# A change to a kernel

A Trainium2 kernel in raw Bass. Each change is traced through the code before it is run; then its result is given, and at the end why.

## The inputs

From the reference program:

~~~python
D_MODEL = 1024
BATCH = 1
SEQ = 256
DEPTH = 1
GRID_W = 64
CTX_LEN = 256
HG_HEADS = 4
HG_DK = 128
HG_DV = 128
GLA_HEADS = 4
GLA_DK = 64
GLA_DV = 128
GLA_GATE_RANK = 16
GLA_GATE_NORM = 16.0
HG_KW = HG_HEADS * HG_DK
HG_VW = HG_HEADS * HG_DV
GLA_KW = GLA_HEADS * GLA_DK
GLA_VW = GLA_HEADS * GLA_DV
D_MIX = HG_VW + GLA_VW
CHUNK = 64
PEER_HEADS = 8
PEER_NKEYS = 128
PEER_EXPERTS = PEER_NKEYS * PEER_NKEYS
PEER_DQ = 256
PEER_TOPK = 16
PEER_BLOCK = 128
ALPHA = (2.0 * DEPTH) ** 0.25
BETA = (8.0 * DEPTH) ** -0.25
EPS = 1e-6
LB_FLOOR = 1e-30
IN_SPLITS = (HG_KW, HG_KW, HG_KW, HG_VW, HG_VW, GLA_KW, GLA_KW, GLA_VW, GLA_VW, GLA_GATE_RANK, GLA_GATE_RANK)
D_IN = sum(IN_SPLITS)
IN_SPLIT_POINTS = [int(p) for p in np.cumsum(IN_SPLITS)[:-1]]
DEPTH_2 = 2
Q_BLOCK = 128
D_MIX_2 = D_MODEL
LRU_WIDTH = D_MIX_2 // 2
LRU_BLOCKS = 8
LRU_BLOCK_W = LRU_WIDTH // LRU_BLOCKS
CONV_W = 4
RG_C = 8.0
ATTN_WIDTH = D_MIX_2 - LRU_WIDTH
DIFF_HEADS = 4
DIFF_DH = DIFF_VDIM // 2
def setup_inputs(seed=0):
    out = dict(first_inputs(seed))
    for name, value in second_inputs(seed + 1).items():
        if name != "x":
            out[name + "_2"] = value
    return out
def setup_inputs(seed=0):
    import zlib
    import numpy as np
    out = dict(_drawn_inputs(seed))
    spreads = {}
    factors = {'ctx': 3.005,
     'c_ctx': 3.117,
     'b_ada': 3.127,
     'b_gk': 8.0,
     'hg_norm': 8.0,
     'gla_norm': 8.0,
     'ln1_g_2': 3.965,
     'ln2_g_2': 2.983,
     'gate_a_b_2': 8.0,
     'gate_x_b_2': 8.0,
     'lam_q1_2': 8.0,
     'lam_k1_2': 4.793,
     'lam_k2_2': 3.232,
     'subln_g_2': 8.0,
     'final_g_2': 2.889}
    for name, (base, spread) in spreads.items():
        noise = np.random.default_rng([zlib.crc32(name.encode()), seed]).standard_normal(out[name].shape)
        drawn = base * np.exp(spread * noise) if base else spread * noise
        out[name] = __import__('jax').numpy.asarray(drawn.astype(out[name].dtype))
    for name, factor in factors.items():
        out[name] = (out[name] * factor).astype(out[name].dtype)
    return out
~~~

## The kernel

This version passes the check below. Parts that the changes do not touch are left out, as marked.

~~~python
from contextlib import ExitStack
import numpy as np
import concourse.bass as bass
from concourse import mybir
F32 = mybir.dt.float32
I32 = mybir.dt.int32
U32 = mybir.dt.uint32
ALU = mybir.AluOpType
ACT = mybir.ActivationFunctionType
AX = mybir.AxisListType
P = 128
D = 1024
C = D // P
# ... lines 14 to 16 left out
U = 4
# ... lines 18 to 34 left out
DEPTH_2 = 2
# ... lines 36 to 50 left out
    at, out = 0, {}
# ... lines 52 to 55 left out
COLS, NVEC = column_map()
# ... lines 57 to 59 left out
        self.sem = sem
        self.base = 0
    def at(self, k):
        return self.base + k
    def passed(self, k):
        self.base += k
class Steps:
    def __init__(self, eng, count, start=0):
        self.eng, self.count, self.k, self.start = eng, count, 0, start
# ... lines 69 to 72 left out
class Core:
    def __init__(self, nc, ctx):
        self.nc, self.ctx = nc, ctx
        self.counts = {}
        self.bank = [ctx.enter_context(nc.psum_tensor(f"bank{i}", [P, 512], F32)) for i in range(8)]
        self.slot = [ctx.enter_context(nc.sbuf_tensor(f"slot{u}", [P, C, P], F32)) for u in range(U)]
        self.landed = [self.count(f"tile_landed_{u}") for u in range(U)]
# ... lines 80 to 82 left out
    def sb(self, ctx, name, shape, dt=F32):
        return ctx.enter_context(self.nc.sbuf_tensor(name, shape, dt))
    def count(self, name):
        if name not in self.counts:
            self.counts[name] = Count(self.ctx.enter_context(self.nc.semaphore(name)))
        return self.counts[name]
    def load_tile(self, sp, u, tile):
        sp.dma_start(self.slot[u][:].rearrange("p c m -> p (c m)"), tile).then_inc(self.landed[u].sem, 16)
def project(core, tiles, T, products, evacuate, next_tiles, engine="vector", done="tiles_out"):
    nc = core.nc
    used, free = core.tiles_used, core.bank_free
    rounds = T // U
    with nc.Block() as block:
        @block.sync
        def _(sp):
            if rounds > 1:
                with sp.Fori(1, rounds) as i:
                    for u in range(U):
                        sp.wait_ge(used.sem, used.at(1 - U) + i * U + u)
                        core.load_tile(sp, u, tiles(i * U + u))
            for u in range(U):
                sp.wait_ge(used.sem, used.at(T - U + u + 1))
                if next_tiles is not None:
                    core.load_tile(sp, u, next_tiles(u))
        @block.tensor
        def _(pe):
            with pe.Fori(0, rounds) as i:
                for u in range(U):
                    pe.wait_ge(core.landed[u].sem, core.landed[u].at(16) + i * 16)
                    pe.wait_ge(free.sem, free.at(u + 1) + i * U)
                    products(pe, i * U + u, u).then_inc(used.sem, 1)
# ... lines 114 to 133 left out
def norm(core, x, n, out, centre, groups, xc, sq):
# ... lines 135 to 137 left out
    scaled, shifted, own = core.count("scaled"), core.count("shifted"), core.count("norm_vector_steps")
    mean, var, std, rstd = core.bank[4], core.bank[5], core.std, core.rstd
    src = xc if centre else x
    n_scaled = C * len(groups)
    with nc.Block() as block:
        @block.tensor
        def _(pe):
            if centre:
                for c in range(C):
                    last = nc.tensor.matmul(mean[:, 0:n], core.avg[:], x[:, c, 0:n], start=(c == 0), stop=(c == C - 1))
                last.then_inc(mean_ready.sem, 1)
            for c in range(C):
                pe.wait_ge(squared.sem, squared.at(c + 1))
                last = nc.tensor.matmul(var[:, 0:n], core.avg[:], sq[:, c, 0:n], start=(c == 0), stop=(c == C - 1))
            last.then_inc(var_ready.sem, 1)
# ... lines 153 to 169 left out
        def _(act):
            for c in range(C):
                if centre:
                    act.wait_ge(centred.sem, centred.at(c + 1))
                nc.scalar.activation(sq[:, c, 0:n], src[:, c, 0:n], ACT.Square).then_inc(squared.sem, 1)
            act.wait_ge(var_ready.sem, var_ready.at(1))
            nc.scalar.activation(std[:, 0:n], var[:, 0:n], ACT.Sqrt, bias=core.col("eps", 0)).then_inc(std_ready.sem, 1)
            k = 0
            for lo, hi, gain, shift in groups:
                for c in range(C):
                    k += 1
                    if shift is not None:
                        act.wait_ge(scaled.sem, scaled.at(k))
                        nc.scalar.activation(out[:, c, lo:hi], out[:, c, lo:hi], ACT.Identity, bias=shift[:, c:c + 1])\
                            .then_inc(shifted.sem, 1)
    mean_ready.passed(1 if centre else 0)
    centred.passed(C if centre else 0)
    squared.passed(C)
    var_ready.passed(1)
    std_ready.passed(1)
# ... lines 190 to 236 stand in the diff
    soft, ls_ready, diff, keyed = (core.count(x) for x in ("softplus_ready", "log_sigmoid_ready", "key_log_ready", "keys_ready"))
    bound, lse = core.count("bounds_ready"), core.count("excess_ready")
    zf = z[:].rearrange("p s t n -> p (s t n)")
    tf = zt[:].rearrange("p s t n -> p (s t n)")
    lf = la[:].rearrange("p s t n -> p (s t n)")
# ... lines 242 to 245 left out
    with nc.Block() as block:
# ... lines 247 to 276 left out
        def _(act):
# ... lines 278 to 285 left out
            nc.scalar.activation(tf, tf, ACT.Ln, bias=one).then_inc(soft.sem, 1)
# ... lines 287 to 296 left out
            nc.scalar.activation(tf, tf, ACT.Ln, bias=one).then_inc(lse.sem, 1)
# ... lines 298 to 301 left out
def kernel_program(nc, a):
    with ExitStack() as ctx:
        core = Core(nc, ctx)
        vec = core.sb(ctx, "vec", [P, NVEC])
        const = core.sb(ctx, "const", [P, N_CONST, P])
        core.avg = core.sb(ctx, "avg", [P, P])
        core.avg_head = core.sb(ctx, "avg_head", [P, P])
        core.std = core.sb(ctx, "std", [P, L])
        core.rstd = core.sb(ctx, "rstd", [P, L])
        core.zeros = core.sb(ctx, "zeros", [P, 512])
        core.vcols = lambda name: vec[:, COLS[name][0]:COLS[name][0] + COLS[name][1]]
        core.col = lambda name, j: vec[:, COLS[name][0] + j:COLS[name][0] + j + 1]
        core.ident = const[:, 0, :]
        core.rot = const[:, 1, :]
        core.iota = const[:, 2, :]
        core.sel = const[:, 3:3 + EXPERTS, :]
        core.before = const[:, 3 + EXPERTS, :]
        core.x1 = core.sb(ctx, "x1", [P, C, N])
# ... lines 320 to 326 stand in the diff
def start(core, a, vec, const):
    nc = core.nc
    loaded, filled = core.count("start_loaded"), core.count("start_filled")
    with nc.Block() as block:
        @block.sync
        def _(sp):
            sp.dma_start(vec[:], a["vec"]).then_inc(loaded.sem, 16)
            for u in range(U):
                core.load_tile(sp, u, a["w_ada"][u])
            sp.dma_start(const[:], a["const"].rearrange("b p n -> p b n")).then_inc(loaded.sem, 16)
            sp.wait_ge(loaded.sem, 32)
        @block.vector
        def _(dve):
            nc.vector.memset(core.avg[:], 1.0 / D).then_inc(filled.sem, 1)
            nc.vector.memset(core.avg_head[:], 1.0 / P).then_inc(filled.sem, 1)
            nc.vector.memset(core.zeros[:], 0.0).then_inc(filled.sem, 1)
            dve.wait_ge(filled.sem, 3)
            dve.sem_inc(core.bank_free.sem, U)
            dve.sem_inc(core.pair_free.sem, 2)
# ... lines 346 to 354 left out
        sb = lambda name, shape, dt=F32: core.sb(ctx, name, shape, dt)
# ... lines 356 to 392 left out
def add_residual(core, a, w, moving, x, out, tmp, gate, next_tiles, load_x=None, alpha=None):
    nc = core.nc
    own = core.count("residual_gated")
# ... lines 396 to 400 left out
            def _(sp):
                sp.dma_start(x[:], load_x).then_inc(loaded.sem, 16)
                sp.wait_ge(loaded.sem, loaded.at(16))
        loaded.passed(16)
    def evacuate(dve, t, u):
        nc.vector.tensor_scalar(tmp[:, u, :], core.bank[u][:, 0:N], gate(t), None, ALU.mult).then_inc(own.sem, 1)
        dve.wait_ge(own.sem, base + t + 1)
        return nc.vector.scalar_tensor_tensor(out[:, bass.ds(t, 1), :], x[:, bass.ds(t, 1), :],
                                              1.0 if alpha is None else alpha,
                                              tmp[:, u:u + 1, :], ALU.mult, ALU.add)
    project(core, lambda t: a[w][t], C, feature_products(core, moving, 0, N), evacuate, next_tiles)
    own.passed(C)
def mixer_inputs(core, a, x, s2, z, v_a, v_b, lat, k_f, k_b, q):
# ... lines 414 to 421 stand in the diff
        loaded = core.count("mixer_loaded")
        with nc.Block() as block:
            @block.sync
            def _(sp):
                sp.dma_start(x[:], a["x"]).then_inc(loaded.sem, 16)
# ... lines 427 to 453 stand in the diff
        h = x
        def to_z(dve, t, u):
            return nc.vector.tensor_copy(s2[:, bass.ds(t, 1), :], core.bank[u][:, :].rearrange("p (o n) -> p o n", o=1))
        zz = s2
        project(core, lambda t: a["w_in"][t], 8, feature_products(core, h, 0, L), to_z, lambda u: a["w_in"][8 + u])
        own = core.count("inputs_spread")
        with nc.Block() as block:
            @block.vector
            def _(dve):
                for d in range(2):
                    for s in range(2):
                        nc.vector.tensor_copy(z[:, s, 6 * d:6 * d + 4, :], zz[:, 4 * d:4 * d + 4, s * NC:s * NC + N])\
                            .then_inc(own.sem, 1)
# ... lines 467 to 472 left out
            def _(dve):
                for k in (k_f, k_b):
                    nc.vector.tensor_copy(k[:, 0, 4:6, :], s2[:, 0:2, 0:NC]).then_inc(own.sem, 1)
                    for j in range(2):
                        nc.vector.tensor_copy(as_grid(k[:, 1, 4 + j:5 + j, :]), swap_grid(s2[:, j:j + 1, NC:L])).then_inc(own.sem, 1)
                for j in range(2):
                    nc.vector.tensor_scalar(as_grid(q[:, 4 + j:5 + j, :]), swap_grid(s2[:, 2 + j:3 + j, NC:L]), 0.125, None, ALU.mult)\
                        .then_inc(own.sem, 1)
# ... lines 481 to 499 left out
        with nc.Block() as block:
# ... lines 501 to 513 left out
            def _(dve):
# ... lines 515 to 520 left out
                for d in range(2):
                    for j in range(2):
                        dve.wait_ge(gated.sem, gated.at(2 * d + j + 1))
                        for s in range(2):
                            nc.vector.tensor_scalar(z[:, s, 6 * d + 4 + j, :], core.bank[4 + 2 * d + j][:, s * NC:s * NC + N],
                                                    core.col("b_gk", 2 * d + j), None, ALU.add).then_inc(own.sem, 1)
# ... lines 527 to 530 left out
            def _(act):
                nc.scalar.activation(q[:, 0:4, :], lat[:, 0:4, :], ACT.Copy).then_inc(core.count("queries_copied").sem, 1)
# ... lines 533 to 538 left out
def running_sums(core, la, b):
    nc = core.nc
    with ExitStack() as ctx:
        keep = core.sb(ctx, "keep", [P, 6 * N])
        filled, summed = core.count("keep_filled"), core.count("sums_ready")
        with nc.Block() as block:
            @block.vector
            def _(dve):
# ... lines 547 to 550 left out
                for s in range(2):
                    src = la[:, s, 0:6, :].rearrange("p t n -> p (t n)")
                    dst = b[:, s, 0:6, :].rearrange("p t n -> p (t n)")
                    nc.vector.tensor_tensor_scan(dst, keep[:], src, 0.0, ALU.mult, ALU.add).then_inc(summed.sem, 1)
                    src = la[:, s, 6:12, :].rearrange("p t n -> p (t n)")
                    dst = b[:, s, 6:12, :].rearrange("p t n -> p (t n)")
                    nc.vector.tensor_tensor_scan(dst[:, ::-1], keep[:], src[:, ::-1], 0.0, ALU.mult, ALU.add).then_inc(summed.sem, 1)
# ... lines 558 to 561 left out
    sb = lambda name, shape, dt=F32: core.sb(ctx, name, shape, dt)
# ... lines 563 to 618 left out
        def _(act):
            for d in range(2):
                for s in range(2):
                    act.wait_ge(gaps.sem, gaps.at(4 * d + 2 * s + 2))
                    nc.scalar.activation(end[:, s, d, :, :], end[:, s, d, :, :], ACT.Exp)
                    nc.scalar.activation(kd[:, s, 6 * d:6 * d + 6, :], kd[:, s, 6 * d:6 * d + 6, :], ACT.Exp).then_inc(decays.sem, 1)
# ... lines 625 to 658 left out
    sb = lambda name, shape, dt=F32: core.sb(ctx, name, shape, dt)
# ... lines 660 to 676 left out
        def _(sp):
            sp.dma_start(mask[:], a["mask"].rearrange("l p n -> p l n")).then_inc(loaded.sem, 16)
            sp.wait_ge(loaded.sem, loaded.at(16))
# ... lines 680 to 722 left out
        def _(act):
            for l in range(LEVELS):
                h, w = 1 << l, l % 2
                act.wait_ge(gaps.sem, gaps.at(2 * l + 2))
                for f, side, sign in ((df, 1, 1.0), (df, 0, -1.0), (db, 0, 1.0), (db, 1, -1.0)):
                    v = halves(f[:, w], h)[:, :, side, :]
                    nc.scalar.activation(v, v, ACT.Exp, scale=sign).then_inc(factors.sem, 1)
# ... lines 730 to 748 left out
def mixer_outputs(core, q, b, st, v_a, v_b, scores, o, la):
# ... lines 750 to 752 left out
    with nc.Block() as block:
        @block.scalar
        def _(act):
            for d in range(2):
                nc.scalar.activation(qd[:, d], b[:, 1, 6 * d:6 * d + 6, :], ACT.Exp).then_inc(decay.sem, 1)
        @block.vector
        def _(dve):
# ... lines 760 to 762 left out
            for g in range(4):
                dve.wait_ge(made.sem, made.at(g + 1))
                src = core.bank[g][:, :].rearrange("p (h n) -> p h n", n=N)
# ... lines 766 to 791 left out
def head_norms(core, ctx, o, lat, mix):
# ... lines 793 to 795 left out
    squared, meant, rooted, own, gated = (core.count(x) for x in ("head_squared", "head_mean", "head_root", "head_vector_steps", "head_gates"))
    with nc.Block() as block:
        @block.scalar
        def _(act):
            nc.scalar.activation(sg[:], lat[:, 4:12, :], ACT.Silu).then_inc(gated.sem, 1)
            for g in range(4):
                nc.scalar.activation(sq[:, 2 * g:2 * g + 2, :], o[:, 2 * g:2 * g + 2, :], ACT.Square).then_inc(squared.sem, 1)
            for g in range(4):
                act.wait_ge(meant.sem, meant.at(g + 1))
                nc.scalar.activation(sq[:, 2 * g:2 * g + 2, :], core.bank[g][:, :].rearrange("p (h n) -> p h n", n=N), ACT.Sqrt,
                                     bias=core.col("eps", 0)).then_inc(rooted.sem, 1)
        @block.tensor
        def _(pe):
            for g in range(4):
                pe.wait_ge(squared.sem, squared.at(g + 1))
                nc.tensor.matmul(core.bank[g][:, :], core.avg_head[:], sq[:, 2 * g:2 * g + 2, :].rearrange("p h n -> p (h n)"),
                                 start=True, stop=True).then_inc(meant.sem, 1)
# ... lines 813 to 826 left out
def retrieval(core, a):
    nc = core.nc
    with ExitStack() as ctx:
        sb = lambda name, shape, dt=F32: core.sb(ctx, name, shape, dt)
# ... lines 831 to 851 left out
        own = core.count("retrieved")
        with nc.Block() as block:
            @block.vector
            def _(dve):
                for c in range(C):
                    nc.vector.tensor_scalar(y[:, c, :], y[:, c, :], core.mod[:, 40 + c, 0:1], None, ALU.mult).then_inc(own.sem, 1)
                dve.wait_ge(own.sem, own.at(C))
                nc.vector.scalar_tensor_tensor(pre[:], core.x1[:], ALPHA, y[:], ALU.mult, ALU.add).then_inc(own.sem, 1)
        own.passed(C + 1)
        norm(core, pre, N, core.x1, True, [(0, N, core.vcols("ln_gamma1"), core.vcols("ln_beta1"))], xc, y)
def choose(core, a, qt, tt, picked):
    nc = core.nc
    with ExitStack() as ctx:
        sb = lambda name, shape, dt=F32: core.sb(ctx, f"{name}_{tt}", shape, dt)
# ... lines 866 to 880 left out
        loaded, scored, own, expd, ready, turned, kept = (
            core.count(x) for x in ("keys_loaded", "keys_scored", "choose_vector_steps", "choice_exp", "choice_ready",
                                    "choice_turned", "choice_kept"))
        with nc.Block() as block:
            @block.sync
            def _(sp):
                sp.dma_start(keys[:], a["keys"]).then_inc(loaded.sem, 16)
                sp.wait_ge(loaded.sem, loaded.at(16))
# ... lines 889 to 902 left out
            def _(dve):
# ... lines 904 to 930 left out
                nc.vector.tensor_tensor(out[:, 2], top[:], top[:, :, 0:1].broadcast_to([P, HEADS, TOPK]), ALU.subtract).then_inc(ready.sem, 1)
# ... lines 932 to 950 left out
            def _(act):
                act.wait_ge(ready.sem, ready.at(1))
                nc.scalar.activation(out[:, 2], out[:, 2], ACT.Exp).then_inc(expd.sem, 1)
# ... lines 954 to 961 left out
def spread_weights(core, ctx, picked, weights):
    nc = core.nc
    B = 4
# ... lines 965 to 967 left out
    rounds = N // (2 * B)
    iota_b = core.iota.rearrange("p (o n) -> p o n", o=1).broadcast_to([P, B, P])
    with nc.Block() as block:
        @block.vector
        def _(dve):
            dve.sem_inc(made.sem, 2)
            with dve.Fori(0, rounds) as i:
                for w in range(2):
                    t0 = i * (2 * B) + w * B
                    dve.wait_ge(made.sem, made.at(w + 1) + i * 2)
                    for j in range(B):
                        nc.vector.tensor_scalar(one_a[:, w, j, :], core.iota, picked[:, 0, bass.ds(t0 + j, 1)], None, ALU.is_equal)\
                            .then_inc(marked.sem, 1)
                        nc.vector.tensor_scalar(one_b[:, w, j, :], core.iota, picked[:, 1, bass.ds(t0 + j, 1)],
                                                picked[:, 2, bass.ds(t0 + j, 1)], ALU.is_equal, ALU.mult).then_inc(marked.sem, 1)
        @block.scalar
        def _(act):
            with act.Fori(0, rounds) as i:
                for w in range(2):
                    act.wait_ge(made.sem, made.at(2 + w + 1) + i * 2)
                    nc.scalar.activation(weights[:, bass.ds(i * (2 * B) + w * B, B), :], core.bank[w][:, :].rearrange("p (b n) -> p b n", n=P),
                                         ACT.Copy).then_inc(kept.sem, 1)
        @block.tensor
        def _(pe):
            pe.sem_inc(kept.sem, 2)
            with pe.Fori(0, rounds) as i:
                for w in range(2):
                    pe.wait_ge(marked.sem, marked.at(2 * B * (w + 1)) + i * (4 * B))
                    pe.wait_ge(kept.sem, kept.at(w + 1) + i * 2)
                    for j in range(B):
                        last = nc.tensor.matmul(core.bank[w][:, j * P:j * P + P], one_b[:, w, j, :], one_a[:, w, j, :], start=True, stop=True)
                    last.then_inc(made.sem, 1)
    marked.passed(2 * N)
    made.passed(2 * rounds + 2)
    kept.passed(2 * rounds + 2)
def zero_banks(core, pe, banks):
    for b in banks:
        core.nc.tensor.matmul(core.bank[b][:, :], core.zeros[:, 0:P], core.zeros[:, :], start=True, stop=False, skip_group_check=True)
def add_products(core, slot, moving, stop=False):
    for m in range(C):
        last = core.nc.tensor.matmul(core.bank[4 + m // 2][:, (m % 2) * N:(m % 2) * N + N], core.slot[slot][:, m, :], moving,
                                     start=False, stop=stop, skip_group_check=True)
    return last
def experts(core, ctx, a, weights, y):
    nc = core.nc
# ... lines 1013 to 1035 stand in the diff
        @block.tensor
        def _(pe):
            def dot(u, w):
# ... lines 1039 to 1055 stand in the diff
            dot(1, 1)
            wait_landed(pe, 2, k)
            pe.wait_ge(weighed.sem, weighed.at(2 * k + 1))
            add_products(core, 2, act_w[:, 0, :]).then_inc(used.sem, 1)
            wait_landed(pe, 3, k)
            pe.wait_ge(weighed.sem, weighed.at(2 * k + 2))
            add_products(core, 3, act_w[:, 1, :], stop=True).then_inc(used.sem, 1)
        @block.scalar
        def _(act):
            act.sem_inc(geled.sem, 1)
            act.wait_ge(used.sem, used.at(1))
            nc.scalar.activation(act_g[:, 0, :], core.bank[0][:, 0:N], ACT.Gelu_apprx_tanh).then_inc(geled.sem, 1)
            act.wait_ge(used.sem, used.at(2))
            nc.scalar.activation(act_g[:, 1, :], core.bank[1][:, 0:N], ACT.Gelu_apprx_tanh).then_inc(geled.sem, 1)
            with act.Fori(1, pairs) as i:
                for w in range(2):
                    act.wait_ge(used.sem, used.at(2 * w) + i * 4)
                    act.wait_ge(weighed.sem, weighed.at(w - 1) + i * 2)
                    nc.scalar.activation(act_g[:, w, :], core.bank[w][:, 0:N], ACT.Gelu_apprx_tanh).then_inc(geled.sem, 1)
        @block.vector
        def _(dve):
            def weigh(i, w):
                nc.vector.tensor_tensor(act_w[:, w, :], act_g[:, w, :],
                                        weights[:, :, bass.ds(i * 2 + w, 1)].rearrange("p t o -> p (t o)"), ALU.mult).then_inc(weighed.sem, 1)
            for w in range(2):
                dve.wait_ge(geled.sem, geled.at(w + 2))
                weigh(0, w)
            with dve.Fori(1, pairs) as i:
                for w in range(2):
# ... lines 1085 to 1090 stand in the diff
                    .then_inc(read.sem, 1)
# ... lines 1092 to 1098 stand in the diff
    with ExitStack() as ctx:
        sb = lambda name, shape, dt=F32: core.sb(ctx, name, shape, dt)
        cos = sb("cos", [P, N])
        sin = sb("sin", [P, N])
        hide = sb("hide", [P, 2, N])
        lam = sb("lam", [P, DEPTH_2, 1])
        gain = sb("gain", [P, DEPTH_2, 2, C])
        positions(core, a, cos, sin, hide, lam, gain)
        x = core.x1
        for l in range(DEPTH_2):
            m = lambda s, l=l: core.mod2[:, 48 * l + 8 * s:48 * l + 8 * s + 8, 0]
# ... lines 1110 to 1151 left out
            def _(sp):
                sp.dma_start(a["out"], core.h[:]).then_inc(stored.sem, 16)
                sp.wait_ge(stored.sem, 16)
# ... lines 1155 to 1160 left out
def positions(core, a, cos, sin, hide, lam, gain):
    nc = core.nc
    with ExitStack() as ctx:
        sb = lambda name, shape, dt=F32: core.sb(ctx, name, shape, dt)
# ... lines 1165 to 1176 left out
        loaded, own, angle, done = core.count("positions_loaded"), core.count("positions_vector_steps"), core.count("angles_ready"), core.count("sines_ready")
        with nc.Block() as block:
            @block.sync
            def _(sp):
                sp.dma_start(row[:], a["pos"].rearrange("(o n) -> o n", o=1).broadcast_to([P, N])).then_inc(loaded.sem, 16)
                sp.dma_start(col[:], a["pos_cols"]).then_inc(loaded.sem, 16)
                sp.dma_start(lv[:], a["lam_rows"].broadcast_to([P, DEPTH_2, 4, DH])).then_inc(loaded.sem, 16)
                sp.wait_ge(loaded.sem, loaded.at(48))
            @block.vector
            def _(dve):
# ... lines 1187 to 1204 left out
                for l in range(DEPTH_2):
                    pairs = lv[:, l].rearrange("p (k two) d -> p k two d", two=2)
                    ins = nc.vector.tensor_tensor(lp[:, 2 * l:2 * l + 2, :], pairs[:, :, 0, :], pairs[:, :, 1, :], ALU.mult)
                steps.then(ins)
                nc.vector.tensor_reduce(ls[:], lp[:], AX.X, ALU.add).then_inc(angle.sem, 1)
# ... lines 1210 to 1215 left out
                dve.wait_ge(done.sem, done.at(3))
# ... lines 1217 to 1221 left out
            def _(act):
                act.wait_ge(angle.sem, angle.at(1))
                nc.scalar.activation(sin[:], ang[:], ACT.Sin).then_inc(done.sem, 1)
                nc.scalar.activation(turns[:], ang[:], ACT.Abs).then_inc(done.sem, 1)
                act.wait_ge(done.sem, done.at(2))
                act.wait_ge(angle.sem, angle.at(2))
                nc.scalar.activation(ls[:], ls[:], ACT.Exp).then_inc(done.sem, 1)
                nc.scalar.activation(cos[:], turns[:], ACT.Sin, scale=-1.0, bias=core.col("halfpi", 0)).then_inc(done.sem, 1)
# ... lines 1230 to 1235 left out
def linear_recurrence(core, ctx, a, l, z, mix):
    nc = core.nc
    sb = lambda name, shape, dt=F32: core.sb(ctx, f"{name}_{l}", shape, dt)
    T = 4
# ... lines 1240 to 1247 left out
    loaded, conved, made, gated, own, act_s, v_s = (core.count(x) for x in (
        "lru_loaded", "conv_ready", "lru_products", "lru_gates", "lru_vector_steps", "lru_scalar_steps", "lru_logs_ready"))
    lamc = core.vcols(f"lru_lambda{l}")
    with nc.Block() as block:
        @block.sync
        def _(sp):
            sp.dma_start(wg[:], a["lru_gates"][l]).then_inc(loaded.sem, 16)
            sp.wait_ge(loaded.sem, loaded.at(16))
# ... lines 1256 to 1287 left out
        def _(pe):
            pe.wait_ge(loaded.sem, loaded.at(16))
            pe.wait_ge(conved.sem, conved.at(1))
            for w in range(2):
                for t in range(T):
                    nc.tensor.matmul(core.bank[2 * w + t // 2][:, (t % 2) * N:(t % 2) * N + N], wg[:, w, t, :], conv[:, t, :],
                                     start=True, stop=True).then_inc(made.sem, 1)
        @block.scalar
        def _(act):
# ... lines 1297 to 1300 left out
            for w, (out, bias) in enumerate(((r, f"gate_a_b{l}"), (i_, f"gate_x_b{l}"))):
                for t in range(T):
                    act.wait_ge(made.sem, made.at(4 * w + t // 2 * 2 + 2))
                    nc.scalar.activation(out[:, t, :], core.bank[2 * w + t // 2][:, (t % 2) * N:(t % 2) * N + N], ACT.Sigmoid,
                                         bias=core.col(bias, t)).then_inc(gated.sem, 1)
# ... lines 1306 to 1313 left out
def attention(core, ctx, a, l, z, v, mix, cos, sin, hide, lam):
    nc = core.nc
    sb = lambda name, shape, dt=F32: core.sb(ctx, f"{name}_{l}", shape, dt)
# ... lines 1317 to 1324 left out
    own, turned, roped, scored, shifted, expd, mixed, flipped, flip_kept, made, copied, squared, meant, rooted = (
        core.count(x) for x in ("att_vector_steps", "half_turned", "roped", "att_scored", "att_shifted", "att_exp", "att_mixed",
                                "att_flipped", "flip_kept", "att_made", "att_copied", "att_squared", "att_mean", "att_root"))
    with nc.Block() as block:
# ... lines 1329 to 1400 left out
        def _(act):
# ... lines 1402 to 1407 left out
            for g in range(2):
                act.wait_ge(meant.sem, meant.at(g + 1))
                nc.scalar.activation(sq[:, 2 * g:2 * g + 2, :], core.bank[6 + g][:, :].rearrange("p (h n) -> p h n", n=N), ACT.Sqrt,
                                     bias=core.col("eps", 0)).then_inc(rooted.sem, 1)
# ... lines 1412 to 1414 left out
def route(core, a, r):
    nc = core.nc
    with ExitStack() as ctx:
        sb = lambda name, shape, dt=F32: core.sb(ctx, name, shape, dt)
# ... lines 1419 to 1434 left out
        ones = sb("route_ones", [P, P])
        shares, place_rows, place_cols, first, table, ht = (r[k] for k in ("shares", "place_rows", "place_cols", "first", "table", "ht"))
        loaded, scored, own, expd, ready, turned, kept, spread, copied, ranked, flipped, flips = (core.count(x) for x in (
# ... lines 1438 to 1441 left out
            def _(sp):
                sp.dma_start(rw[:], a["router"]).then_inc(loaded.sem, 16)
                sp.wait_ge(loaded.sem, loaded.at(16))
# ... lines 1445 to 1533 left out
            def _(act):
                for q in range(4):
                    act.wait_ge(flipped.sem, flipped.at(q + 1))
                    nc.scalar.activation(ht[:, q // 2, 512 * (q % 2):512 * (q % 2) + 512], core.bank[4 + q][:, :], ACT.Copy).then_inc(flips.sem, 1)
                act.wait_ge(ready.sem, ready.at(1))
                nc.scalar.activation(e[:], e[:], ACT.Exp).then_inc(expd.sem, 1)
# ... lines 1540 to 1542 left out
def feed_forward(core, ctx, gu, down, hid, next_tiles, x, gate):
    nc = core.nc
    sg = core.sb(ctx, "silu", [P, 2, N])
    used, free = core.tiles_used, core.pair_free
    silued, ready, read = core.count("ffn_silu"), core.count("ffn_hidden"), core.count("ffn_read")
# ... lines 1548 to 1583 left out
        def _(act):
            with act.Fori(0, R1) as i:
                for w in range(2):
                    act.wait_ge(used.sem, used.at(2 * w + 1) + i * U)
                    nc.scalar.activation(sg[:, w, :], core.bank[2 * w][:, 0:N], ACT.Silu).then_inc(silued.sem, 1)
# ... lines 1589 to 1609 left out
def routed_feed_forward(core, ctx, a, x, gate):
    nc = core.nc
    sb = lambda name, shape, dt=F32: core.sb(ctx, name, shape, dt)
# ... lines 1613 to 1624 left out
    used, free = core.tiles_used, core.pair_free
    silued, ready = core.count("ffn_silu"), core.count("ffn_hidden")
    picks, gathered, xg_ready, backs, y_kept, scattered, added, offs = (core.count(n) for n in (
        "picks_ready", "tokens_gathered", "gathered_copied", "backs_ready", "outputs_kept", "outputs_scattered", "outputs_added",
        "place_offset"))
    own = core.count("round_vector_steps")
# ... lines 1631 to 1633 left out
    T = U * R
# ... lines 1635 to 1639 left out
    with nc.Block() as block:
# ... lines 1641 to 1655 left out
        def _(pe):
# ... lines 1657 to 1666 left out
            with pe.Fori(0, n_rounds(pe)) as k:
                with pe.Fori(0, R1) as i:
                    pe.wait_ge(xg_ready.sem, xg_ready.at(2) + k * 2)
                    for u in range(U):
                        pe.wait_ge(core.landed[u].sem, core.landed[u].at(16) + k * (16 * R) + i * 16)
# ... lines 1672 to 1676 left out
                for t in range(FT):
                    u = t % U
                    pe.wait_ge(core.landed[u].sem, core.landed[u].at(16 * (R1 + t // U + 1)) + k * (16 * R))
# ... lines 1680 to 1687 left out
                for s in range(4):
                    if s < 2:
                        pe.wait_ge(xg_ready.sem, xg_ready.at(2 + s + 1) + k * 2)
                    else:
                        pe.wait_ge(added.sem, added.at(2 * (s - 1)) + k * C)
# ... lines 1693 to 1697 left out
        def _(act):
# ... lines 1699 to 1704 left out
            with act.Fori(0, n_rounds(act)) as k:
                with act.Fori(0, R1) as i:
                    for w in range(2):
                        act.wait_ge(used.sem, used.at(2 * w + 1) + k * T + i * U)
                        nc.scalar.activation(sg[:, w, :], core.bank[2 * w][:, 0:M], ACT.Silu).then_inc(silued.sem, 1)
# ... lines 1710 to 1714 left out
        def _(dve):
# ... lines 1716 to 1722 left out
            with dve.Fori(0, n_rounds(dve)) as k:
# ... lines 1724 to 1726 left out
                nc.vector.tensor_tensor(off[:], core.col("partition", 0), first[:, bass.ds(k, 1)], ALU.add).then_inc(offs.sem, 1)
# ... lines 1728 to 1731 left out
                with dve.Fori(0, R1) as i:
                    for w in range(2):
                        dve.wait_ge(silued.sem, silued.at(w + 1) + k * FT + i * 2)
# ... lines 1735 to 1738 left out
                        dve.sem_inc(ready.sem, 1)
                for s in range(4):
                    dve.wait_ge(scattered.sem, scattered.at(s + 1) + k * 4)
                    for j in range(2):
                        m = 2 * s + j
                        nc.vector.scalar_tensor_tensor(x[:, m, :], core.bank[6 + s % 2][:, j * N:j * N + N], gate[:, m:m + 1], x[:, m, :],
                                                       ALU.mult, ALU.add).then_inc(added.sem, 1)
def as_columns(v):
    return np.ascontiguousarray(v.reshape(-1, P).T)
def as_tiles(w):
    k, m = w.shape
    return np.ascontiguousarray(w.reshape(k // P, P, m // P, P).transpose(2, 1, 0, 3)).reshape(m // P, P, k)
# ... lines 1751 to 1770 left out
def lay_out(x, c, ctx, c_ctx, w_ada, b_ada, w_in, w_gk2, b_gk, hg_lower_bounds, hg_norm, gla_norm,
# ... lines 1772 to 1781 left out
        at, n = COLS[name]
# ... lines 1783 to 1795 left out
    half = np.arange(P) % (DH // 2)
    put("inv_freq", (np.float32(10000.0) ** (-(2 * half).astype(np.float32) / np.float32(DH)))[:, None])
    put("one", 1.0)
    put("eps", EPS)
    put("halfpi", TWO_PI / 4)
    put("partition", np.arange(P, dtype=np.float32)[:, None])
    for l in range(DEPTH_2):
        for name, v in (("ada_b", ada_b_2), ("ln1_g", ln1_g_2), ("ln2_g", ln2_g_2), ("conv_w", conv_w_2), ("conv_b", conv_b_2),
                        ("gate_a_b", gate_a_b_2), ("gate_x_b", gate_x_b_2), ("lru_lambda", lru_lambda_2), ("subln_g", subln_g_2)):
# ... lines 1805 to 1811 stand in the diff
    hq, hff, hfb, hi, hg, gq, gk, gv, gg = (w[:, at[i]:at[i + 1]] for i in range(9))
    a["w_in"] = as_tiles(np.concatenate([hff, hfb, gk, gq, hq, hg, gg, hi, gv], axis=1))
    a["w_rank"] = np.ascontiguousarray(w[:, at[9]:at[11]].reshape(C, P, 32).transpose(1, 0, 2))
    a["w_gk2"] = np.ascontiguousarray(w_gk2[0].transpose(1, 0, 2))
    a["w_out"] = as_tiles(w_out[0])
    a["w_query"] = as_tiles(peer_w_query[0])
    a["keys"] = np.ascontiguousarray(peer_sub_keys[0].transpose(2, 0, 1))
    a["peer_u"] = np.ascontiguousarray(peer_u[0].reshape(P, P, C, P).transpose(0, 3, 2, 1)).reshape(P, P, D)
    a["peer_v"] = peer_v[0].reshape(P, P, D)
    a["w_in_2"] = np.concatenate([as_tiles(w_in_2[l]) for l in range(DEPTH_2)])
# ... lines 1822 to 1824 left out
        for w_, src in enumerate((gate_a_w_2, gate_x_w_2)):
# ... lines 1826 to 1851 left out
~~~

## The check

Each version is built for the chip and then run in the instruction-level simulator with its race detector on. The run must end, and the outputs must be finite and agree with the reference within bounds. A version can fail by a data race, a semaphore race, a deadlock, NaN or inf, wrong values, a read of memory that it has not written, or a refusal by the build. The simulator fills memory that was never written with NaN and refuses most reads of bytes that still belong to an earlier tile.

## Change 1, to the kernel above

~~~diff
--- before.py
+++ after.py
@@ -190,47 +190,91 @@
     own.passed(1)
     scaled.passed(n_scaled)
     shifted.passed(sum(C for g in groups if g[3] is not None))
-def modulation(core, tiles, T, lhs_cols, n, bias, out, next_tiles):
+def modulation(core, a):
     nc = core.nc
     used = core.tiles_used
-    rounds = T // U
-    added = core.count("modulation_added")
-    with nc.Block() as block:
-        @block.sync
-        def _(sp):
-            with sp.Fori(1, rounds) as i:
+    S = 6
+    summed, column, added, silued, own = (core.count(n) for n in ("mod_rows_summed", "mod_columns_made", "mod_added", "vector_silu", "mod_vector_steps"))
+    with ExitStack() as ctx:
+        cs = core.sb(ctx, "cs", [P, C, 2])
+        acc = core.sb(ctx, "acc", [P, 2, 2, D])
+        ones = core.sb(ctx, "ones_col", [P, 2])
+        with nc.Block() as block:
+            @block.sync
+            def _(sp):
+                with sp.Fori(1, S * C // U) as i:
+                    for u in range(U):
+                        sp.wait_ge(used.sem, used.at(1 - U) + i * U + u)
+                        core.load_tile(sp, u, a["w_ada"][i * U + u])
                 for u in range(U):
-                    sp.wait_ge(used.sem, used.at(1 - U) + i * U + u)
-                    core.load_tile(sp, u, tiles(i * U + u))
-            for u in range(U):
-                sp.wait_ge(used.sem, used.at(T - U + u + 1))
-                core.load_tile(sp, u, next_tiles(u))
-        @block.tensor
-        def _(pe):
-            with pe.Fori(0, rounds) as i:
-                for u in range(U):
-                    pe.wait_ge(core.landed[u].sem, core.landed[u].at(16) + i * 16)
+                    sp.wait_ge(used.sem, used.at(S * C - U + u + 1))
+                    core.load_tile(sp, u, a["w_in"][u])
+            @block.scalar
+            def _(act):
+                nc.scalar.activation(cs[:].rearrange("p c n -> p (c n)"), core.vcols("c"), ACT.Silu).then_inc(silued.sem, 1)
+                nc.scalar.activation(core.c2s[:].rearrange("p c n -> p (c n)"), core.vcols("c_2"), ACT.Silu).then_inc(silued.sem, 1)
+            def round_(dve, i, vectors, s0):
+                k = 0
+                for w in range(2):
+                    if not isinstance(i, int):
+                        dve.wait_ge(column.sem, column.at(w + 1) + i * 2 - 2)
                     for c in range(C):
-                        last = nc.tensor.matmul(core.bank[0][:, bass.ds((i * U + u) * n, n)], core.slot[u][:, c, :],
-                                                lhs_cols[:, c, 0:n], start=(c == 0), stop=(c == C - 1))
-                    last.then_inc(used.sem, 1)
-        @block.vector
-        def _(dve):
-            dve.wait_ge(used.sem, used.at(T))
-            nc.vector.tensor_tensor(out[:, :, :], core.bank[0][:, 0:T * n].rearrange("p (t n) -> p t n", n=n),
-                                    bias, ALU.add).then_inc(added.sem, 1)
-    used.passed(T)
-    added.passed(1)
+                        t = w * C + c
+                        dve.wait_ge(core.landed[t % U].sem, core.landed[t % U].at(16 * (t // U + 1)) + i * (16 * 4))
+                        src = core.slot[t % U][:].rearrange("p c m -> p (c m)")
+                        for j in range(vectors):
+                            if c > 0:
+                                dve.wait_ge(own.sem, own.at(s0 + k - vectors + 1) + i * (16 * vectors))
+                            if c == 0:
+                                ins = nc.vector.tensor_scalar(acc[:, w, j, :], src, cs[:, c, j:j + 1], None, ALU.mult)
+                            else:
+                                ins = nc.vector.scalar_tensor_tensor(acc[:, w, j, :], src, cs[:, c, j:j + 1], acc[:, w, j, :], ALU.mult, ALU.add)
+                            ins.then_inc(own.sem, 1)
+                            k += 1
+                        dve.wait_ge(own.sem, own.at(s0 + k) + i * (16 * vectors))
+                        dve.sem_inc(used.sem, 1)
+                    dve.sem_inc(summed.sem, 1)
+            @block.vector
+            def _(dve):
+                nc.vector.memset(ones[:], 1.0).then_inc(added.sem, 1)
+                dve.wait_ge(silued.sem, silued.at(1))
+                round_(dve, 0, 2, 0)
+                with dve.Fori(1, S // 2) as i:
+                    round_(dve, i, 1, 16)
+                dve.wait_ge(column.sem, column.at(S))
+                nc.vector.tensor_tensor(core.mod[:, 0:16, :], core.bank[0][:, 0:32].rearrange("p (t n) -> p t n", n=2),
+                                        core.vcols("b_ada")[:, 0:16].rearrange("p (t n) -> p t n", n=1).broadcast_to([P, 16, 2]), ALU.add)\
+                    .then_inc(added.sem, 1)
+                nc.vector.tensor_tensor(core.mod[:, 16:48, 0], core.bank[1][:, 0:32], core.vcols("b_ada")[:, 16:48], ALU.add)\
+                    .then_inc(added.sem, 1)
+                dve.wait_ge(added.sem, added.at(3))
+                nc.vector.tensor_scalar(core.mod[:, 8:16, :], core.mod[:, 8:16, :], 1.0, None, ALU.add).then_inc(added.sem, 1)
+                nc.vector.tensor_scalar(core.mod[:, 32:40, :], core.mod[:, 32:40, :], 1.0, None, ALU.add).then_inc(added.sem, 1)
+            @block.tensor
+            def _(pe):
+                pe.wait_ge(added.sem, added.at(1))
+                for w in range(2):
+                    pe.wait_ge(summed.sem, summed.at(w + 1))
+                    for m in range(C):
+                        for j in range(2):
+                            t = 2 * (w * C + m) + j
+                            last = nc.tensor.matmul(core.bank[0][:, t:t + 1], acc[:, w, j, m * P:m * P + P], ones[:, 0:1], start=True, stop=True)
+                    last.then_inc(column.sem, 1)
+                with pe.Fori(1, S // 2) as i:
+                    for w in range(2):
+                        pe.wait_ge(summed.sem, summed.at(w + 1) + i * 2)
+                        for m in range(C):
+                            last = nc.tensor.matmul(core.bank[1][:, bass.ds((i - 1) * (2 * C) + w * C + m, 1)], acc[:, w, 0, m * P:m * P + P], ones[:, 0:1],
+                                                    start=True, stop=True)
+                        last.then_inc(column.sem, 1)
+    used.passed(S * C)
+    silued.passed(2)
+    summed.passed(S)
+    column.passed(S)
+    added.passed(5)
+    own.passed(32 + 32)
     for u in range(U):
-        core.landed[u].passed(16 * rounds)
-def silu_vector(core, x, out):
-    nc = core.nc
-    done = core.count("vector_silu")
-    with nc.Block() as block:
-        @block.scalar
-        def _(act):
-            nc.scalar.activation(out, x, ACT.Silu).then_inc(done.sem, 1)
-    done.passed(1)
+        core.landed[u].passed(16 * S * C // U)
 def gates(core, z, la, k_f, k_b, zt, lb):
     nc = core.nc
     own_a, own_v = core.count("gates_scalar_steps"), core.count("gates_vector_steps")
@@ -320,7 +364,9 @@
         core.mod = core.sb(ctx, "mod", [P, 48, 2])
         core.mod2 = core.sb(ctx, "mod2", [P, DEPTH_2 * 48, 1])
         core.h = core.sb(ctx, "h", [P, C, N])
+        core.c2s = core.sb(ctx, "c2s", [P, C, 1])
         start(core, a, vec, const)
+        modulation(core, a)
         first_mixer(core, a)
         retrieval(core, a)
         second_block(core, a)
@@ -414,8 +460,6 @@
     nc = core.nc
     with ExitStack() as ctx:
         sb = lambda name, shape, dt=F32: core.sb(ctx, name, shape, dt)
-        cs = sb("cs", [P, C, 2])
-        c2s = sb("c2s", [P, C, 1])
         rank_w = sb("rank_w", [P, C, 32])
         gk2 = sb("gk2", [16, 2, 256])
         rank = sb("rank", [16, 2, L])
@@ -427,27 +471,7 @@
                 sp.dma_start(rank_w[:], a["w_rank"]).then_inc(loaded.sem, 16)
                 sp.dma_start(gk2[:], a["w_gk2"]).then_inc(loaded.sem, 16)
                 sp.wait_ge(loaded.sem, loaded.at(48))
-            @block.scalar
-            def _(act):
-                done = core.count("vector_silu")
-                nc.scalar.activation(cs[:].rearrange("p c n -> p (c n)"), core.vcols("c"), ACT.Silu).then_inc(done.sem, 1)
-                nc.scalar.activation(c2s[:].rearrange("p c n -> p (c n)"), core.vcols("c_2"), ACT.Silu).then_inc(done.sem, 1)
         loaded.passed(48)
-        core.count("vector_silu").passed(2)
-        bias = core.vcols("b_ada").rearrange("p (t n) -> p t n", n=1).broadcast_to([P, 48, 2])
-        modulation(core, lambda t: a["w_ada"][t], 48, cs, 2, bias, core.mod, lambda u: a["ada_w_2"][u])
-        o0 = COLS["ada_b0"][0]
-        mb = sb("mb", [P, DEPTH_2 * 48, 1])
-        copied = core.count("mod_copied")
-        with nc.Block() as block:
-            @block.vector
-            def _(dve):
-                for l in range(DEPTH_2):
-                    nc.vector.tensor_copy(mb[:, 48 * l:48 * l + 48, 0], core.vcols(f"ada_b{l}")).then_inc(copied.sem, 1)
-                nc.vector.tensor_scalar(core.mod[:, 8:16, :], core.mod[:, 8:16, :], 1.0, None, ALU.add).then_inc(copied.sem, 1)
-                nc.vector.tensor_scalar(core.mod[:, 32:40, :], core.mod[:, 32:40, :], 1.0, None, ALU.add).then_inc(copied.sem, 1)
-        copied.passed(4)
-        modulation(core, lambda t: a["ada_w_2"][t], DEPTH_2 * 48, c2s, 1, mb[:], core.mod2, lambda u: a["w_in"][u])
         gain = [core.mod[:, 8:16, j] for j in range(2)]
         shift = [core.mod[:, 0:8, j] for j in range(2)]
         norm(core, x, L, x, True, [(0, NC, gain[1], shift[1]), (NC, L, gain[0], shift[0])], x, s2)
@@ -1013,23 +1037,38 @@
     T = P
     act_g = core.sb(ctx, "act_g", [P, 2, N])
     act_w = core.sb(ctx, "act_w", [P, 2, N])
+    side = core.sb(ctx, "side", [P, 2, C, P])
     used = core.tiles_used
-    dots, geled, weighed, read = core.count("expert_dots"), core.count("expert_gelu"), core.count("expert_weighed"), core.count("expert_sums")
+    geled, weighed, read = core.count("expert_gelu"), core.count("expert_weighed"), core.count("expert_sums")
+    side_landed = [core.count(f"ada_landed_{w}") for w in range(2)]
+    side_used, side_added = core.count("ada_used"), core.count("ada_added")
     pairs = T // 2
+    SIDE = DEPTH_2 * 48
+    side_rounds = SIDE // 2
+    ada = a["ada_w_2"]
     def wait_landed(pe, u, k):
         pe.wait_ge(core.landed[u].sem, core.landed[u].at(16) + k * 16)
+    def load_side(sp, w, tile):
+        sp.dma_start(side[:, w].rearrange("p c m -> p (c m)"), tile).then_inc(side_landed[w].sem, 16)
     with nc.Block() as block:
         @block.sync
         def _(sp):
-            def refill(i, last):
+            def refill(i, last, with_side):
                 order = (a["peer_v"][i * 2 - 1], a["peer_u"][i * 2 + 1], a["peer_v"][i * 2],
                          a["peer_v"][i * 2 + 1] if last else a["peer_u"][i * 2 + 2])
                 for u, tile in enumerate(order):
                     sp.wait_ge(used.sem, used.at(u - 3) + i * 4)
                     core.load_tile(sp, u, tile)
-            with sp.Fori(1, pairs - 1) as i:
-                refill(i, False)
-            refill(pairs - 1, True)
+                    if with_side and u % 2:
+                        sp.wait_ge(side_used.sem, side_used.at(u // 2 - 1) + i * 2)
+                        load_side(sp, u // 2, ada[i * 2 + u // 2])
+            for w in range(2):
+                load_side(sp, w, ada[w])
+            with sp.Fori(1, side_rounds) as i:
+                refill(i, False, True)
+            with sp.Fori(side_rounds, pairs - 1) as i:
+                refill(i, False, False)
+            refill(pairs - 1, True, False)
             sp.wait_ge(used.sem, used.at(2 * T))
             for u in range(U):
                 core.load_tile(sp, u, a["w_in_2"][u])
@@ -1039,17 +1078,27 @@
                 for c in range(C):
                     last = nc.tensor.matmul(core.bank[w][:, 0:N], core.slot[u][:, c, :], core.h[:, c, :], start=(c == 0), stop=(c == C - 1))
                 last.then_inc(used.sem, 1)
-            zero_banks(core, pe, range(4, 8))
-            wait_landed(pe, 0, 0)
-            dot(0, 0)
-            with pe.Fori(0, pairs - 1) as i:
+            def round_(i, with_side):
                 for w, (su, sv) in enumerate(((1, 2), (3, 0))):
                     wait_landed(pe, su, i)
                     pe.wait_ge(geled.sem, geled.at(w + 1) + i * 2)
                     dot(su, 1 - w)
+                    if with_side:
+                        pe.wait_ge(side_landed[w].sem, side_landed[w].at(16) + i * 16)
+                        for c in range(C):
+                            last = nc.tensor.matmul(core.bank[2][:, bass.ds(i * 2 + w, 1)], side[:, w, c, :], core.c2s[:, c, :],
+                                                    start=(c == 0), stop=(c == C - 1))
+                        last.then_inc(side_used.sem, 1)
                     wait_landed(pe, sv, i + (1 if sv == 0 else 0))
                     pe.wait_ge(weighed.sem, weighed.at(w + 1) + i * 2)
                     add_products(core, sv, act_w[:, w, :]).then_inc(used.sem, 1)
+            zero_banks(core, pe, range(4, 8))
+            wait_landed(pe, 0, 0)
+            dot(0, 0)
+            with pe.Fori(0, side_rounds) as i:
+                round_(i, True)
+            with pe.Fori(side_rounds, pairs - 1) as i:
+                round_(i, False)
             k = pairs - 1
             wait_landed(pe, 1, k)
             pe.wait_ge(geled.sem, geled.at(2 * k + 1))
@@ -1085,6 +1134,10 @@
                     dve.wait_ge(geled.sem, geled.at(w + 2) + i * 2)
                     dve.wait_ge(used.sem, used.at(2 * w - 1) + i * 4)
                     weigh(i, w)
+            dve.wait_ge(side_used.sem, side_used.at(SIDE))
+            for l in range(DEPTH_2):
+                nc.vector.tensor_tensor(core.mod2[:, 48 * l:48 * l + 48, 0], core.bank[2][:, 48 * l:48 * l + 48], core.vcols(f"ada_b{l}"), ALU.add)\
+                    .then_inc(side_added.sem, 1)
             dve.wait_ge(used.sem, used.at(2 * T))
             for b in range(4):
                 nc.vector.tensor_copy(y[:, 2 * b:2 * b + 2, :], core.bank[4 + b][:, :].rearrange("p (m n) -> p m n", n=N))\
@@ -1092,7 +1145,9 @@
     used.passed(2 * T)
     for u in range(U):
         core.landed[u].passed(16 * (2 * T // U))
-    for s, k in ((geled, T + 1), (weighed, T), (read, 4)):
+    for w in range(2):
+        side_landed[w].passed(16 * side_rounds)
+    for s, k in ((geled, T + 1), (weighed, T), (read, 4), (side_used, SIDE), (side_added, DEPTH_2)):
         s.passed(k)
 def second_block(core, a):
     nc = core.nc
@@ -1805,7 +1860,7 @@
             put(f"{name}{l}", as_columns(v[l]))
     a["vec"] = vec
     a["const"], a["mask"] = constants()
-    a["w_ada"] = as_tiles(w_ada[0])
+    a["w_ada"] = np.ascontiguousarray(w_ada[0].reshape(C, P, 6, D).transpose(2, 0, 1, 3)).reshape(6 * C, P, D)
     a["ada_w_2"] = np.concatenate([as_tiles(ada_w_2[l]) for l in range(DEPTH_2)])
     w = w_in[0]
     at = np.cumsum([0, 512, 512, 512, 512, 512, 256, 256, 512, 512, 16, 16])
~~~

### Trace

1. The diff in order.
- `modulation(core, a)` replaces the tiled version and `silu_vector`. It touches slots 0 to 3, `acc` [P,2,2,D], `cs`, `ones`, banks 0 and 1, `core.mod`, `core.c2s`, and semaphores `used`, `landed`, `mod_rows_summed`, `mod_columns_made`, `mod_added`, `vector_silu`, `mod_vector_steps`.
- `kernel_program` gets `core.c2s` and calls `modulation` after `start`.
- `mixer_inputs` loses `cs`, `c2s`, the SiLU block, both modulation calls, `mb`, and the two additions of 1.0 to `core.mod`.
- `experts` gains `side` [P,2,C,P], bank 2, `ada_landed_0/1`, `ada_used`, `ada_added`, and writes `core.mod2`.
- `lay_out` changes the order of `a["w_ada"]`.

2. Layout. `reshape(C, P, 6, D).transpose(2, 0, 1, 3)` makes tile `s*C + c` hold rows c*128..c*128+127 of section s, as [128,1024]. That is the slot's shape, and there are still 48 tiles. In `round_`, trip i with w and c uses tile 16i + 8w + c, so s = 2i + w. This agrees.

3. Landings. `core.landed[t % U].at(16 * (t // U + 1)) + i * (16 * 4)`: t = 0 waits for 16 on slot 0, t = 15 for 64 on slot 3. Trip 1 at t = 0 waits for 80, the fifth load; trip 2 at t = 15 waits for 192, the twelfth. The total passed is 16*48/4 = 192. `start` issues the first four loads. The next load on a slot is held by `used.at(1 - U) + i * U + u`: i = 1, u = 0 needs 1; i = 11, u = 3 needs 44. `used` rises only after `own.at(s0 + k)` covers all reads of that slot. No reload can overtake a read.

4. Accumulation order. Could an accumulate read a stale `acc`? In trip 0 there are two vectors: op k waits for `k - 2 + 1` = k - 1 completions, which covers op k-2, its predecessor on the same j. In trip 1, s0 = 16 and the offset is 16, so op k waits for 32 + k, everything before it. Trip 0 makes 32 steps and trips 1 and 2 make 16 each; `own.passed(32 + 32)` matches. The Trainium skill's VectorE page says that the drain does not make a same-engine read-after-write safe; these semaphore waits do.

5. Reuse of `acc`. Trip 1, w = 0 waits for column 1+2-2 = 1; trip 2, w = 1 waits for 2+4-2 = 4. These are the matmuls that read that half in the previous trip. `summed` rises only after `own` is complete, so TensorE sees finished sums. Its waits are 1, 2, then 3, 4, 5, 6; column ends at 6 = S. No cycle appears.

6. PSUM. Each matmul takes lhsT [128,128] and moving [128,1], writing one fp32 column with `start=True, stop=True`. Does each start harm its neighbours in the bank? `first_mm` clears bits, not data, and no group accumulates afterwards, so earlier columns survive. Trip 1 writes bank 1 columns 0 to 15 and trip 2 writes 16 to 31; bank 0 gets columns 0 to 31. VectorE reads both only after `column.at(S)`, so there is no collision.

7. Small waits. `ones` is written by the memset, and TensorE waits for `added.at(1)`. `cs` is ready at `silued.at(1)`; a second SiLU follows on the same in-order queue. `added` becomes 3 only after memset and both additions, and the pre-increment operations wait for that.

8. Who writes `core.mod`, column by column? The tensor is [P, 48, 2], newly allocated in `kernel_program`; the printed lines of `start` write `vec`, `const`, `avg`, `avg_head`, `zeros` and slots 0 to 3, not `mod`. The first addition writes `core.mod[:, 0:16, :]`, both columns. The second writes `core.mod[:, 16:48, 0]`, column 0 only. The old version wrote `out[:, :, :]`, all 48 by 2. So `core.mod[:, 16:48, 1]` has no writer now.

9. Does anything read that part? `tensor_scalar(core.mod[:, 8:16, :], ...)` lies inside 0:16 and is covered. The next line is `nc.vector.tensor_scalar(core.mod[:, 32:40, :], core.mod[:, 32:40, :], 1.0, None, ALU.add)`. Its input takes both columns of rows 32 to 39, so eight elements per partition, `mod[:, 32:40, 1]`, are read without ever being written. The wait `added.at(3)` orders the instruction but supplies no bytes. The old code had the same line over a completely filled tensor; this one does not. The read occurs on every schedule, before the first mixer. In the printed code later users of those rows use column 0, but the access itself is refused or meets the NaN fill.

10. `experts`, side loads. Trip 1 waits `side_used` 1 for w = 0 and 2 for w = 1; trip 47 waits 93 and 94. The last tile is ada[95], and SIDE = 96. TensorE waits `side_landed` 16 + 16i, with 48 landings per half. In refill 1, u = 1 waits `used` 2 (slot 1's dot in trip 0), then side_used 1, which comes from matmuls directly after that dot and needs no later load. No cycle.

11. Bank 2 columns 0 to 95 hold side products; scalar reads use banks 0 and 1, and the sums use 4 to 7. VectorE reads bank 2 after `side_used.at(96)`. `core.mod2` is fully written there before `second_block`. `core.c2s` is written in the earlier block. The `side` tensor adds 8 KiB per partition; the `experts` total cannot be formed from the printed lines.

12. The semaphores and the PSUM use close. The fault of step 9 is certain and comes early: an in-place add over `core.mod[:, 32:40, :]` takes column 1, which nothing writes. The forecast is a refused read of unwritten memory; the alternative naming would be NaN on the way, since those bytes hold NaN.

Verdict before the run: it reads memory that it has not written, or goes out of bounds (chance of passing: 6 in 100).

### Result

The version read memory that it had not written, or went out of bounds.

~~~text
RuntimeError: Attempt to read data for sbuf tensor mod (id: 18) accessed memory that's partially uninitialized
~~~

## Trying a fix

Step 9 found this fault: the message's "partially uninitialized" tensor `mod` matches `core.mod[:, 32:40, :]`, whose column 1 has no writer. The repair must confine that add to column 0, the only column `core.mod[:, 16:48, 0]` fills; a further writer would only supply unused bytes.

~~~diff
--- before.py
+++ after.py
@@ -250,5 +250,5 @@
                 dve.wait_ge(added.sem, added.at(3))
                 nc.vector.tensor_scalar(core.mod[:, 8:16, :], core.mod[:, 8:16, :], 1.0, None, ALU.add).then_inc(added.sem, 1)
-                nc.vector.tensor_scalar(core.mod[:, 32:40, :], core.mod[:, 32:40, :], 1.0, None, ALU.add).then_inc(added.sem, 1)
+                nc.vector.tensor_scalar(core.mod[:, 32:40, 0], core.mod[:, 32:40, 0], 1.0, None, ALU.add).then_inc(added.sem, 1)
             @block.tensor
             def _(pe):
~~~

The patched input is eight values per partition, all written by the second addition and covered by `added.at(3)`. The increment stays, so `added.passed(5)` still holds. No printed later read takes column 1 of rows 16 to 47. The remaining risks are a left-out line that does, and the 8 KiB per partition that `side` adds in `experts`; the space was probably settled when the build succeeded, so both weigh little. Chance of passing: 88 in 100.

The patched version passed the check.

The pass confirms that this read was the fault, and that nothing the check ran reads the unwritten elements later; it was not run on a chip. When handed in, "unused bytes" rested partly on left-out lines. The patch cures the fault by removing the read, adds no order and keeps the whole change. It gives up nothing that change 1 computed: change 1 had already dropped column 1 of rows 16 to 47. "Must" was too strong: the second addition could also fill both columns, with the values of column 0 repeated in column 1, since bank 1 holds one vector only.

## Why change 1 failed

The check refuses a read of SBUF elements that nothing has written by an operation such as this `tensor_scalar`, even though it works element by element; the rule comes from the check and its message. Before the change the same line was safe because `out[:, :, :]` filled all 48 by 2 elements first. The neighbouring add over `core.mod[:, 8:16, :]` lies inside the part still filled.

On a chip (not run) the printed later users of `core.mod` beyond row 15 that can be seen take column 0, and the add works element by element, so column 1 garbage would stay there. Harm is not shown; left-out lines keep it from being settled.

The trace in hindsight. The forecast was right, and by the true cause: steps 8 and 9 decide the case and hold. The recounts hold: 48 tiles, 192 per slot, 64 vector steps, column 6, `side_used` 96. Step 9's remark that later users of those rows use column 0 is loose: no printed later line reads rows 32 to 39, and the printed use above row 15, `core.mod[:, 40 + c, 0:1]`, reads rows 40 to 47. The forecast does not rest on it. The patched version's pass settles, for the simulator, the doubts closed in steps 3 to 7, 10 and 11, including the `experts` space that could not be totalled.

To carry over. When a change narrows the writes to part of a tensor, compare the slice of every kept read of that tensor, in place or not, with the slices now written, index by index; a wait that orders the operation does not supply the missing elements.
